# Overflow pass of the expert layer: place of the gate transposes on PE and ACT, and the order of PSUM banks for the eight combine products

A Trainium2 kernel in raw Bass, reviewed for correctness before it was run.

## The reference

~~~python
import math
import jax
import jax.numpy as jnp
from jax import lax
import numpy as np
D_MODEL = 1024
BATCH = 1
SEQ = 128
DEPTH = 2
DEC_BATCH = 1
DEC_SEQ = 256
PAST_LEN = 128
GRID_W = 64
N_MIXERS = 2
N_HY = (DEPTH + 1) // 2
N_RG = DEPTH // 2
HY_ORDER = 2
HY_SHORT = 3
FILTER_BANDS = 16
FILTER_EMB = 1 + 2 * FILTER_BANDS
FILTER_HIDDEN = 64
FILTER_EPS = 1e-6
MIN_DECAY = math.log(1e-2) / 0.3
MAX_DECAY = math.log(1e-2) / 1.5
D_RNN = D_MODEL
RG_BLOCK = 256
RG_NBLOCKS = D_RNN // RG_BLOCK
RG_CONV = 4
RG_C = 8.0
N_EXPERTS = 16
N_GROUPS = 4
EXPERTS_PER_GROUP = N_EXPERTS // N_GROUPS
TOP_K = 2
D_EXPERT = 1024
MOE_BLOCK = 128
NORM_EPS = 1e-6
kernel_name = 'hybrid_hyena_rglru_moe_diffusion_step'
def rms_norm(x, g):
    x32 = x.astype(jnp.float32)
    y = x32 * lax.rsqrt(jnp.mean(x32 * x32, axis=-1, keepdims=True) + NORM_EPS)
    return (y * g.astype(jnp.float32)).astype(x.dtype)
def depthwise_conv(x, w, b):
    width = w.shape[0]
    n = x.shape[-2]
    pad_l = (width - 1) // 2
    pad_r = width - 1 - pad_l
    xp = jnp.pad(x, [(0, 0)] * (x.ndim - 2) + [(pad_l, pad_r), (0, 0)])
    y = b
    for k in range(width):
        y = y + w[k] * xp[..., k:k + n, :]
    return y
def seq_conv(x, w, b, rows):
    if rows is None:
        return depthwise_conv(x, w, b)
    bsz, length, ch = x.shape
    y = depthwise_conv(x.reshape(bsz, rows, length // rows, ch), w, b)
    return y.reshape(bsz, length, ch)
def hyena_filter_spectrum(length, f_w1, f_b1, f_freq, f_w2, f_b2, f_w3):
    f32 = jnp.float32
    t = jnp.linspace(0.0, 1.0, length, dtype=f32)[:, None]
    w = (2.0 * math.pi / length) * jnp.arange(length, dtype=f32)[:, None]
    bands = jnp.linspace(1e-4, FILTER_BANDS - 1, FILTER_BANDS, dtype=f32)[None, :]
    z = jnp.concatenate([t, jnp.cos(bands * w), -jnp.sin(bands * w)], axis=-1)
    freq = f_freq.astype(f32)
    h = jnp.sin(freq * (z @ f_w1.astype(f32) + f_b1.astype(f32)))
    h = jnp.sin(freq * (h @ f_w2.astype(f32) + f_b2.astype(f32)))
    h = (h @ f_w3.astype(f32)).reshape(length, 2, HY_ORDER, D_MODEL)
    deltas = jnp.abs(jnp.linspace(MIN_DECAY, MAX_DECAY, D_MODEL, dtype=f32))
    h = h * jnp.exp(-t[:, :, None, None] * deltas)
    h_fwd = h[:, 0]
    h_bwd = h[1:, 1]
    norm = jnp.sum(jnp.abs(h_fwd), axis=0) + jnp.sum(jnp.abs(h_bwd), axis=0) + FILTER_EPS
    k = jnp.concatenate([h_fwd, jnp.zeros((1, HY_ORDER, D_MODEL), f32), h_bwd[::-1]], axis=0) / norm
    return jnp.fft.rfft(k, axis=0)
def long_conv(z, spec, skip):
    length = z.shape[1]
    zf = jnp.fft.rfft(z, n=2 * length, axis=1)
    y = jnp.fft.irfft(zf * spec[None], n=2 * length, axis=1)[:, :length]
    return y + z * skip.astype(jnp.float32)
def hyena_mixer(h, rows, w_in, b_in, conv_w, conv_b, f_w1, f_b1, f_freq, f_w2, f_b2, f_w3, f_skip,
                w_out, b_out):
    u = seq_conv(h @ w_in + b_in, conv_w, conv_b, rows).astype(jnp.float32)
    v, *gates = jnp.split(u, HY_ORDER + 1, axis=-1)
    spec = hyena_filter_spectrum(h.shape[1], f_w1, f_b1, f_freq, f_w2, f_b2, f_w3)
    z = v
    for n in range(HY_ORDER):
        z = gates[n] * long_conv(z, spec[:, n], f_skip[n])
    return z.astype(h.dtype) @ w_out + b_out
def linear_scan(a, b, h0, reverse):
    if reverse:
        a, b = jnp.flip(a, axis=1), jnp.flip(b, axis=1)
    b = b.at[:, 0].add(a[:, 0] * h0)
    def combine(left, right):
        return right[0] * left[0], right[0] * left[1] + right[1]
    _, hs = lax.associative_scan(combine, (a, b), axis=1)
    return jnp.flip(hs, axis=1) if reverse else hs
def rglru_mixer(h, h0, rows, w_in, b_in, conv_w, conv_b, wa, ba, wx, bx, lam, w_out, b_out):
    f32 = jnp.float32
    gate_br, rec = jnp.split(h @ w_in + b_in, 2, axis=-1)
    rec = seq_conv(rec, conv_w, conv_b, rows).astype(f32)
    bsz, length, _ = rec.shape
    rec_blk = rec.reshape(bsz, length, RG_NBLOCKS, RG_BLOCK)
    def block_linear(wblk, bias):
        y = jnp.einsum('blnc,ncd->blnd', rec_blk, wblk.astype(f32))
        return y.reshape(bsz, length, D_RNN) + bias.astype(f32)
    scans = []
    for d in range(2):
        r_gate = jax.nn.sigmoid(block_linear(wa[d], ba[d]))
        i_gate = jax.nn.sigmoid(block_linear(wx[d], bx[d]))
        log_a = -RG_C * r_gate * jax.nn.softplus(-lam[d].astype(f32))
        b = jnp.sqrt(-jnp.expm1(2.0 * log_a)) * (i_gate * rec)
        scans.append(linear_scan(jnp.exp(log_a), b, h0[:, d].astype(f32), reverse=(d == 1)))
    y = (scans[0] + scans[1]) * jax.nn.gelu(gate_br.astype(f32))
    return y.astype(h.dtype) @ w_out + b_out, scans[0], scans[1]
def moe_ffn(h, router_w, router_bias, w1, w3, w2):
    bsz, length, dim = h.shape
    n_tok = bsz * length
    xf = h.reshape(n_tok, dim)
    scores = jax.nn.softmax((xf @ router_w).astype(jnp.float32), axis=-1)
    sel = scores + router_bias.astype(jnp.float32)
    group_score = lax.top_k(sel.reshape(n_tok, N_GROUPS, EXPERTS_PER_GROUP), TOP_K)[0].sum(-1)
    best_group = jnp.argmax(group_score, axis=-1)
    in_group = (jnp.arange(N_EXPERTS) // EXPERTS_PER_GROUP)[None, :] == best_group[:, None]
    _, idx = lax.top_k(jnp.where(in_group, sel, -jnp.inf), TOP_K)
    gates = jnp.take_along_axis(scores, idx, axis=-1)
    gates = gates / jnp.sum(gates, axis=-1, keepdims=True)
    n_assign = n_tok * TOP_K
    flat_e = idx.reshape(-1).astype(jnp.int32)
    order = jnp.argsort(flat_e)
    sorted_e = flat_e[order]
    tok = (order // TOP_K).astype(jnp.int32)
    counts = jnp.zeros((N_EXPERTS,), jnp.int32).at[flat_e].add(1)
    padded = (counts + MOE_BLOCK - 1) // MOE_BLOCK * MOE_BLOCK
    pad_end = jnp.cumsum(padded)
    pad_start = pad_end - padded
    start = jnp.cumsum(counts) - counts
    dest = pad_start[sorted_e] + jnp.arange(n_assign, dtype=jnp.int32) - start[sorted_e]
    n_blocks = -(-n_assign // MOE_BLOCK) + N_EXPERTS
    slot_tok = jnp.full((n_blocks * MOE_BLOCK,), n_tok, jnp.int32).at[dest].set(tok)
    x_pad = jnp.concatenate([xf, jnp.zeros((1, dim), xf.dtype)], axis=0)
    xb = x_pad[slot_tok].reshape(n_blocks, MOE_BLOCK, dim)
    block_start = jnp.arange(n_blocks, dtype=jnp.int32) * MOE_BLOCK
    block_e = jnp.minimum(jnp.searchsorted(pad_end, block_start, side='right'), N_EXPERTS - 1)
    def expert_block(args):
        xblk, e = args
        return (jax.nn.silu(xblk @ w1[e]) * (xblk @ w3[e])) @ w2[e]
    yb = lax.map(expert_block, (xb, block_e)).reshape(n_blocks * MOE_BLOCK, dim)
    y_assign = yb[dest] * gates.reshape(-1)[order][:, None].astype(yb.dtype)
    out = jax.ops.segment_sum(y_assign, tok, num_segments=n_tok)
    return out.reshape(bsz, length, dim)
def run_stream(x, cond, h0_all, rows, collect_state, p):
    silu_c = jax.nn.silu(cond)
    finals = []
    for i in range(DEPTH):
        mod = (silu_c @ p['ada_w'][i] + p['ada_b'][i])[:, None, :]
        sh1, sc1, g1, sh2, sc2, g2 = jnp.split(mod, 6, axis=-1)
        h = rms_norm(x, p['norm_mix'][i]) * (1 + sc1) + sh1
        j = i // N_MIXERS
        if i % N_MIXERS == 0:
            m = hyena_mixer(h, rows, p['hy_w_in'][j], p['hy_b_in'][j], p['hy_conv_w'][j],
                            p['hy_conv_b'][j], p['hy_f_w1'][j], p['hy_f_b1'][j], p['hy_f_freq'][j],
                            p['hy_f_w2'][j], p['hy_f_b2'][j], p['hy_f_w3'][j], p['hy_f_skip'][j],
                            p['hy_w_out'][j], p['hy_b_out'][j])
        else:
            m, h_fwd, h_bwd = rglru_mixer(h, h0_all[:, j], rows, p['rg_w_in'][j], p['rg_b_in'][j],
                                          p['rg_conv_w'][j], p['rg_conv_b'][j], p['rg_wa'][j],
                                          p['rg_ba'][j], p['rg_wx'][j], p['rg_bx'][j],
                                          p['rg_lambda'][j], p['rg_w_out'][j], p['rg_b_out'][j])
            if collect_state:
                finals.append(jnp.stack([h_fwd[:, -1], h_bwd[:, 0]], axis=1))
        x = x + g1 * m
        h = rms_norm(x, p['norm_moe'][i]) * (1 + sc2) + sh2
        x = x + g2 * moe_ffn(h, p['router_w'], p['router_bias'], p['moe_w1'][i], p['moe_w3'][i],
                             p['moe_w2'][i])
    y = rms_norm(x, p['norm_final'])
    if collect_state:
        return y, jnp.stack(finals, axis=1).astype(x.dtype)
    return y
def setup_inputs(seed: int = 0) -> dict:
    key = jax.random.key(seed)
    ks = iter(jax.random.split(key, 64))
    f32 = jnp.float32
    D = D_MODEL
    def nrm(shape, scale):
        return jax.random.normal(next(ks), shape, f32) * scale
    lam_u = jax.random.uniform(next(ks), (N_RG, 2, D_RNN), f32, 0.9, 0.999)
    lam_a = lam_u ** (1.0 / RG_C)
    return {
        'x_prompt': nrm((BATCH, SEQ, D), 1.0),
        'x_sample': nrm((DEC_BATCH, DEC_SEQ, D), 1.0),
        'state_rglru': nrm((DEC_BATCH, N_RG, 2, D_RNN), 0.5),
        'c': nrm((DEC_BATCH, D), 1.0),
        'c_ctx': nrm((D,), 1.0),
        'ada_w': nrm((DEPTH, D, 6 * D), 0.5 * D ** -0.5),
        'ada_b': nrm((DEPTH, 6 * D), 0.02),
        'norm_mix': 1.0 + nrm((DEPTH, D), 0.05),
        'norm_moe': 1.0 + nrm((DEPTH, D), 0.05),
        'norm_final': 1.0 + nrm((D,), 0.05),
        'hy_w_in': nrm((N_HY, D, (HY_ORDER + 1) * D), D ** -0.5),
        'hy_b_in': nrm((N_HY, (HY_ORDER + 1) * D), 0.02),
        'hy_conv_w': nrm((N_HY, HY_SHORT, (HY_ORDER + 1) * D), HY_SHORT ** -0.5),
        'hy_conv_b': nrm((N_HY, (HY_ORDER + 1) * D), 0.02),
        'hy_f_w1': nrm((N_HY, FILTER_EMB, FILTER_HIDDEN), FILTER_EMB ** -0.5),
        'hy_f_b1': nrm((N_HY, FILTER_HIDDEN), 0.1),
        'hy_f_freq': 1.0 + nrm((N_HY, FILTER_HIDDEN), 0.1),
        'hy_f_w2': nrm((N_HY, FILTER_HIDDEN, FILTER_HIDDEN), FILTER_HIDDEN ** -0.5),
        'hy_f_b2': nrm((N_HY, FILTER_HIDDEN), 0.1),
        'hy_f_w3': nrm((N_HY, FILTER_HIDDEN, 2 * HY_ORDER * D), FILTER_HIDDEN ** -0.5),
        'hy_f_skip': nrm((N_HY, HY_ORDER, D), 0.5),
        'hy_w_out': nrm((N_HY, D, D), D ** -0.5),
        'hy_b_out': nrm((N_HY, D), 0.02),
        'rg_w_in': nrm((N_RG, D, 2 * D_RNN), D ** -0.5),
        'rg_b_in': nrm((N_RG, 2 * D_RNN), 0.02),
        'rg_conv_w': nrm((N_RG, RG_CONV, D_RNN), RG_CONV ** -0.5),
        'rg_conv_b': nrm((N_RG, D_RNN), 0.02),
        'rg_wa': nrm((N_RG, 2, RG_NBLOCKS, RG_BLOCK, RG_BLOCK), RG_BLOCK ** -0.5),
        'rg_ba': nrm((N_RG, 2, D_RNN), 0.1),
        'rg_wx': nrm((N_RG, 2, RG_NBLOCKS, RG_BLOCK, RG_BLOCK), RG_BLOCK ** -0.5),
        'rg_bx': nrm((N_RG, 2, D_RNN), 0.1),
        'rg_lambda': jnp.log(lam_a) - jnp.log1p(-lam_a),
        'rg_w_out': nrm((N_RG, D_RNN, D), D_RNN ** -0.5),
        'rg_b_out': nrm((N_RG, D), 0.02),
        'router_w': nrm((D, N_EXPERTS), D ** -0.5),
        'router_bias': nrm((N_EXPERTS,), 0.01),
        'moe_w1': nrm((DEPTH, N_EXPERTS, D, D_EXPERT), D ** -0.5),
        'moe_w3': nrm((DEPTH, N_EXPERTS, D, D_EXPERT), D ** -0.5),
        'moe_w2': nrm((DEPTH, N_EXPERTS, D_EXPERT, D), D_EXPERT ** -0.5),
    }
def reference(x_prompt, x_sample, state_rglru, c, c_ctx, ada_w, ada_b, norm_mix, norm_moe,
              norm_final, hy_w_in, hy_b_in, hy_conv_w, hy_conv_b, hy_f_w1, hy_f_b1, hy_f_freq,
              hy_f_w2, hy_f_b2, hy_f_w3, hy_f_skip, hy_w_out, hy_b_out, rg_w_in, rg_b_in,
              rg_conv_w, rg_conv_b, rg_wa, rg_ba, rg_wx, rg_bx, rg_lambda, rg_w_out, rg_b_out,
              router_w, router_bias, moe_w1, moe_w3, moe_w2):
    p = dict(ada_w=ada_w, ada_b=ada_b, norm_mix=norm_mix, norm_moe=norm_moe, norm_final=norm_final,
             hy_w_in=hy_w_in, hy_b_in=hy_b_in, hy_conv_w=hy_conv_w, hy_conv_b=hy_conv_b,
             hy_f_w1=hy_f_w1, hy_f_b1=hy_f_b1, hy_f_freq=hy_f_freq, hy_f_w2=hy_f_w2,
             hy_f_b2=hy_f_b2, hy_f_w3=hy_f_w3, hy_f_skip=hy_f_skip, hy_w_out=hy_w_out,
             hy_b_out=hy_b_out, rg_w_in=rg_w_in, rg_b_in=rg_b_in, rg_conv_w=rg_conv_w,
             rg_conv_b=rg_conv_b, rg_wa=rg_wa, rg_ba=rg_ba, rg_wx=rg_wx, rg_bx=rg_bx,
             rg_lambda=rg_lambda, rg_w_out=rg_w_out, rg_b_out=rg_b_out, router_w=router_w,
             router_bias=router_bias, moe_w1=moe_w1, moe_w3=moe_w3, moe_w2=moe_w2)
    ctx_h0 = jnp.zeros((x_prompt.shape[0], N_RG, 2, D_RNN), x_prompt.dtype)
    y_prompt, new_state_rglru = run_stream(x_prompt, c_ctx[None, :], ctx_h0, None, True, p)
    rows = x_sample.shape[1] // GRID_W
    y_sample = run_stream(x_sample, c, state_rglru, rows, False, p)
    return (y_prompt, y_sample, new_state_rglru)
_drawn_inputs = setup_inputs
def setup_inputs(seed=0):
    import zlib
    import numpy as np
    out = dict(_drawn_inputs(seed))
    spreads = {}
    factors = {'hy_b_in': 3.042,
     'hy_conv_b': 6.264,
     'hy_f_freq': 3.79,
     'hy_b_out': 2.677,
     'rg_ba': 3.978,
     'rg_b_out': 8.0}
    for name, (base, spread) in spreads.items():
        noise = np.random.default_rng([zlib.crc32(name.encode()), seed]).standard_normal(out[name].shape)
        drawn = base * np.exp(spread * noise) if base else spread * noise
        out[name] = jnp.asarray(drawn.astype(out[name].dtype))
    for name, factor in factors.items():
        out[name] = (out[name] * factor).astype(out[name].dtype)
    return out
~~~

## The kernel before

This version passed the check below.

Parts that the change does not touch are left out, as marked.

~~~python
from contextlib import ExitStack
import collections
import math
import numpy as np
import concourse.bass as bass
from concourse import mybir
F32 = mybir.dt.float32
BF16 = mybir.dt.bfloat16
I32 = mybir.dt.int32
ALU = mybir.AluOpType
ACT = mybir.ActivationFunctionType
AX = mybir.AxisListType.X
P = 128
D = 1024
KD = D // P
CTX, LAT, GRID = 128, 256, 64
N = CTX + LAT
NT = N // P
TILES = ((0,), (1, 2))
HALF = 512
LAYERS, NE, NG = 2, 16, 4
SLOTS = 10
UNROLL = 2
WORDS = 4096
EPS = 1e-6
BIG = 1e30
SH1, SC1, G1, SH2, SC2, G2 = range(6)
BASE = 64
EXTRA = 32
NX = (N - BASE) // EXTRA
_COLS = [("ident", P), ("earlier_rows", P // 2), ("all_rows", P // 2), ("ones", 32), ("iota_base", BASE), ("iota_extra", EXTRA), ("limits", NX), ("desc", NE)]
_HYENA_COLS = [("fwd_lat", 2 * LAT), ("fwd_ctx", CTX), ("inv_lat", 4 * LAT // 2), ("inv_ctx", CTX)]
COL, NCOL = {}, 0
# ... lines 34 to 36 left out
NKEPT = COL["fwd_lat"][0]
NEARLY = COL["ones"][1]
HB, HW, HCB = 0, 24, 96
SKIP, RB, RW, RCB, LAM = 0, 16, 32, 64, 72
BA, BX, ST, NMIX, NMOE = 0, 16, 32, 48, 64
ADAB, BO = 0, 96
FCOL, COND, RBIAS = 120, 88, 80
IN_ORDER = tuple(range(KD))
PAIRED = (0, 4, 1, 5, 2, 6, 3, 7)
NORM_ORDER = (IN_ORDER, IN_ORDER, PAIRED, IN_ORDER)
NORM_BANK = (0, 0, 2, 2)
def out_bank(l, dc):
    return (dc + 2) % 8 if l else dc
BY_ACT = 5
def filter_times(n):
    return np.arange(n) if n == CTX else np.concatenate([np.arange(0, n, 2), np.arange(1, n, 2)])
def constants():
# ... lines 54 to 62 left out
    put("iota_base", np.tile(np.arange(BASE), (P, 1)))
    put("iota_extra", np.tile(np.arange(EXTRA), (P, 1)))
    put("desc", np.tile(NE - np.arange(NE), (P, 1)))
    put("limits", np.tile(BASE + EXTRA * np.arange(NX), (P, 1)))
# ... lines 67 to 102 left out
PER = dict(sq=8, ss_mm=1, rms=1, rinv=1, rb_mm=1, nrm=8, hT_act=BY_ACT, hT_dve=KD - BY_ACT, ada_mm=12, o_mm=8, x_upd=8,
# ... lines 104 to 108 left out
MOE_RELEASE = ("w13_last", "w13_last", "w13_last", "w13_last", "w2_first", "w2_mm")
# ... lines 110 to 118 left out
ADDED, SPREAD, GATED, X_ADDED, X_BEGUN = 16, 8, 1, 9, 1
DVE_BASE_LINKS, DVE_EXTRA_LINKS = 3, 2
PIECE = 2048
ADA = LAYERS * 24
X_AT, A_AT, FIRST_AT = (0, 1), (2, 3, 14), (2, 3, 14, 7, 8, 9, 0, 1)
K_AT, W_AT = 4 * PIECE, 10 * PIECE
ACC_AT = 15 * PIECE
HYENA_AT = ACC_AT + NT * D
CT_AT = HYENA_AT + NCOL - NKEPT
UNITS = 4
# ... lines 129 to 177 left out
def program(nc, A, y_prompt, y_sample, new_state):
    where, (pool, pool_order, pool_count) = plan(), pool_plan()
    with ExitStack() as ctx:
        def sb(name, shape, dt=F32):
            return ctx.enter_context(nc.sbuf_tensor(name, shape, dt))
        sems = {}
        def S(name):
            if name not in sems:
                sems[name] = ctx.enter_context(nc.semaphore(name))
# ... lines 187 to 194 left out
        RG = sb("RG", [P, HALF])[:, :]
        MOD = sb("MOD", [P, LAYERS, 48, 2])
        MODA = sb("MODA", [P, 2 * LAYERS, KD, 2])
# ... lines 198 to 202 left out
        VT = sb("VT", [P, 4, P])
# ... lines 204 to 207 left out
        PS = ctx.enter_context(nc.psum_tensor("PS", [P, 8, HALF], F32))
# ... lines 209 to 267 left out
        Xpick = cut(misc, 1088, NT * EXTRA).rearrange("p (t r) -> p t r", t=NT)
        Xgpick = cut(misc, 1184, NT * P).rearrange("p (t r) -> p t r", t=NT)
        Xxg = cut(misc, 1568, 256)
        XxT = cut(misc, 1824, 256).rearrange("p (c m) -> p c m", m=P)
        XgpT = cut(misc, 2080, N)
        Xhid = cut(misc, 2464, 256)
        XhidT = cut(pre[:, :, :].rearrange("p a n -> p (a n)"), 0, 256).rearrange("p (c m) -> p c m", m=P)
# ... lines 275 to 395 left out
        def _(act):
# ... lines 397 to 399 left out
            act.dma_start(window, A["window"]).then_inc(S("win_in"), 16)
            act.dma_start(lags, A["lag"]).then_inc(S("lag_in"), 16)
            act.dma_start(cst[:, NEARLY:NKEPT], A["cst"][:, NEARLY:NKEPT]).then_inc(S("cst_in"), 16)
            act.dma_start(hyena_cst, A["cst"][:, NKEPT:NCOL]).then_inc(S("hyena_in"), 16)
            act.dma_start(rw[:, :, :], A["router_cols"]).then_inc(S("rw_in"), 16)
            act.wait_ge(S("v_in"), 16)
            a.activation(pre[:, 0, 0:16], cond, ACT.Sigmoid).then_inc(S("c_sig"), 1)
            def emptied(key, dst):
                u = pool[key][0]
                act.wait_ge(S("pl_mm"), u + 1)
                a.activation(dst, PS[:, 3 + u % 5, 0:dst.shape[1]], ACT.Copy).then_inc(S("pl_act"), 1)
            def argument(i, parts):
                act.wait_ge(S("f_mm"), i + 1)
                act.wait_ge(S("f_fb"), i + 1)
                a.activation(f_arg[0:parts, :], PS[0:parts, 1, 0:N], ACT.Identity, bias=f_bias[0:parts, :],
                             scale=fcols[0:parts, 1:2]).then_inc(S("f_arg"), 1)
            def sine(i, parts, dst):
                act.wait_ge(S("f_red"), i + 1)
                a.activation(dst, f_arg[0:parts, :], ACT.Sin).then_inc(S("f_sin"), 1)
            def squares(tag, ks, sem=None, value=0):
                for n, k in enumerate(ks):
                    if sem is not None:
                        act.wait_ge(S(sem), value + n)
                    a.activation(h_ch[:, k, :], xc[:, k, :], ACT.Square).then_inc(S("sq"), 1)
            argument(0, 64)
            sine(0, 64, f_h1)
            argument(1, P)
            sine(1, P, stack[:, 0, :])
            act.wait_ge(S("f_sin"), 2)
            a.activation(stack[0:64, 1, :], stack[0:64, 0, :], ACT.Copy)
            a.activation(stack[64:P, 1, :], stack[64:P, 0, :], ACT.Copy, scale=-1.0).then_inc(S("f_stack"), 1)
            def norm_root(tag):
                act.wait_ge(S("ss_mm"), tag + 1)
                a.activation(rs, PS[:, NORM_BANK[tag], 0:96], ACT.Sqrt, bias=eps, scale=1.0 / D).then_inc(S("rms"), 1)
            def modulate(tag):
                l = tag // 2
                sh = SH2 if tag % 2 else SH1
                act.wait_ge(S("modA"), tag + 1)
                for k in range(BY_ACT):
                    act.wait_ge(S("nrm"), before("nrm", tag) + k + 1)
                    for s, cs in streams:
                        ins = a.activation(hT3[:, k, cs], hT3[:, k, cs], ACT.Identity,
                                           bias=MOD[:, l, 8 * sh + k, s:s + 1], scale=MODA[:, tag, k, s:s + 1])
                    ins.then_inc(S("hT_act"), 1)
            def table(function):
                a.activation(small[:, 99:100], eps, function).then_inc(S("table"), 1)
            def norm(tag, sem, value):
                if tag:
                    table(ACT.Sqrt)
                squares(tag, NORM_ORDER[tag], sem, value)
                norm_root(tag)
                modulate(tag)
            def expert_layer(l):
                with act.Fori(0, NE // UNROLL) as group:
                    for r in range(UNROLL):
                        e = group * UNROLL + r
                        extra = act.value_load(counts_i[0:1, bass.ds(e, 1)], min_val=0, max_val=NX)
                        done = act.value_load(counts_i[0:1, NE:][0:1, bass.ds(e, 1)], min_val=0, max_val=2 * LAYERS * NX)
                        act.wait_ge(S("w1_mm"), before("w1_mm", l) + e + 1)
                        a.activation(hid, PS[:, 2, :], ACT.Sigmoid).then_inc(S("sig"), 1)
                        with act.If(extra > 0):
                            with act.Fori(0, extra) as j:
                                n = done + j
                                act.wait_ge(S("x_gpT_mm"), n + 1)
                                a.activation(XgpT, PS[:, 7, 0:N], ACT.Copy).then_inc(S("x_gpT"), 1)
                                act.wait_ge(S("x_xT_mm"), n + 1)
                                a.activation(XxT, PS[:, 1, 0:256].rearrange("p (c m) -> p c m", m=P), ACT.Copy) \
                                    .then_inc(S("x_xT"), 1)
                                act.wait_ge(S("x_w1_mm"), X_BEGUN + n + 1)
                                a.activation(Xhid, PS[:, 4, 0:256], ACT.Sigmoid).then_inc(S("x_sig"), 1)
                                act.wait_ge(S("x_hT_mm"), n + 1)
                                a.activation(XhidT, PS[:, 0, 0:256].rearrange("p (c m) -> p c m", m=P), ACT.Copy) \
                                    .then_inc(S("x_hT"), 1)
                        act.wait_ge(S("hidT_mm"), before("hidT_mm", l) + e + 1)
                        a.activation(hidT, PS[:, 2, :].rearrange("p (c m) -> p c m", m=P), ACT.Copy) \
                            .then_inc(S("hidT"), 1)
                        if r:
                            with act.If(group < NE // UNROLL - 1):
                                for i, bank in enumerate(TOKEN_BANKS):
                                    act.wait_ge(S("xT_mm"), before("xT_mm", l) + 2 * group + i + 3)
                                    a.activation(xT[:, i, :, :], PS[:, bank, :].rearrange("p (c m) -> p c m", m=P), ACT.Copy) \
                                        .then_inc(S("xT"), 1)
                        if r:
                            act.wait_ge(S("gpT_mm"), before("gpT_mm", l) + group + 1)
                            act.wait_ge(S("c_mm"), SPREAD + before("c_mm", l) + 8 * group)
                            a.activation(gpT, PS[:, 3, 0:N], ACT.Copy).then_inc(S("gpT"), 1)
            def spectrum(i):
                for ft in (0, 2):
                    for r in range(2):
                        emptied(("K", i, ft, r), spec[i][r][:, ft, :])
            def filter_abs(i):
                act.wait_ge(S("pl_dve"), pool["rows", i, NT - 1, 1][2])
                if i:
                    act.wait_ge(S("pl_mm"), pool["sums", i - 1][0] + 1)
                a.activation(fab, fb, ACT.Abs).then_inc(S("f_abs"), 1)
                a.activation(f_abs[i // 2], fa, ACT.Abs).then_inc(S("f_abs"), 1)
            def ada_rows(g):
                act.wait_ge(S("ada_mm"), 8 * g + 8)
                if g:
                    act.wait_ge(S("pl_mm"), pool["mod", g - 1][0] + 1)
                a.activation(RG, PS[:, 2, :], ACT.Copy).then_inc(S("rows_ev"), 1)
            def in_tile(ct):
                act.wait_ge(S("in_mm0"), ct + 1)
                if ct >= 2:
                    act.wait_ge(S("cv_done0"), ct - 1)
                a.activation(pre[:, ct % 2, :], PS[:, ct % 2, 0:N], ACT.Identity,
                             bias=VT[:, 0, HB + ct:HB + ct + 1]).then_inc(S("in_ev0"), 1)
                act.wait_ge(S("in_ev0"), ct + 1)
                dst = (acc_ch, h_ch, misc3)[ct // 8][:, ct % 8, :]
                a.activation(dst, pre[:, ct % 2, :], ACT.Identity, bias=VT[:, 0, HCB + ct:HCB + ct + 1],
                             scale=VT[:, 0, HW + 24 + ct:HW + 25 + ct]).then_inc(S("cv_mid0"), 1)
            def skip(i):
                n, hh = i // 2, i % 2
                act.wait_ge(S("pl_mm"), pool["z", i, NT - 1][0] + 1)
                for b in range(4):
                    ct = 4 * hh + b
                    a.activation(zf[hh][:, b, :], zf[hh][:, b, :], ACT.Copy,
                                 scale=half_skip[:, 8 * n + ct:8 * n + ct + 1]).then_inc(S("zs"), 1)
            def z_rows(i):
                for t in range(NT):
                    emptied(("z", i, t), z_tok[:, t, :])
            def mixer0():
                act.wait_ge(S("x_in"), 16)
                squares(0, NORM_ORDER[0])
                norm_root(0)
                filter_abs(0)
                spectrum(0)
                ada_rows(0)
                filter_abs(1)
                spectrum(1)
                modulate(0)
                for ct in range(24):
                    in_tile(ct)
                    if ct in (1, 3):
# ... lines 534 to 564 left out
            def gate_tiles(j):
                d, n = j % 2, j // 2
                R, I, E, Q = sets[j % 3]
# ... lines 568 to 622 left out
            for l in range(LAYERS):
# ... lines 624 to 629 left out
                def token_tile(i):
                    act.wait_ge(S("tok_mm"), before("tok_mm", l) + i + 1)
                    a.activation(h[:, i // 2, i % 2 * HALF:i % 2 * HALF + HALF].rearrange("p (k c) -> p k c", k=4),
                                 PS[:, 2 + i, :].rearrange("p (c k) -> p k c", k=4), ACT.Copy).then_inc(S("tok"), 1)
                table(ACT.Exp)
                act.wait_ge(S("rt_mm"), before("rt_mm", l) + 1)
                a.activation(pre[:, 0, :], PS[:, 0, 0:N], ACT.Copy).then_inc(S("rt_ev"), 1)
                token_tile(0)
                act.wait_ge(S("rt_max"), before("rt_max", l) + 1)
# ... lines 639 to 641 left out
                for i, bank in enumerate(TOKEN_BANKS):
                    act.wait_ge(S("xT_mm"), before("xT_mm", l) + i + 1)
                    a.activation(xT[:, i, :, :], PS[:, bank, :].rearrange("p (c m) -> p c m", m=P), ACT.Copy) \
                        .then_inc(S("xT"), 1)
                act.wait_ge(S("route"), before("route", l) + 1)
# ... lines 647 to 665 left out
        def _(pe):
            def mm(out, lhsT, rhs, start, stop):
                return nc.tensor.matmul(out, lhsT, rhs, start=start, stop=stop)
            def tr(out, in_):
                n = in_.shape[0]
                return nc.tensor.transpose(out, in_, ident[0:n, 0:n])
# ... lines 672 to 694 left out
            def mod_columns(g):
                bank = take(("mod", g))
                pe.wait_ge(S("rows_ev"), g + 1)
                for c in range(4):
                    last = tr(PS[:, bank, P * c:P * c + P], RG[:, P * c:P * c + P])
                last.then_inc(S("pl_mm"), 1)
            def filter_rows(i):
# ... lines 702 to 726 left out
            def z_rows(i):
                pe.wait_ge(S("fold"), i + 1)
                for t in range(NT):
                    bank = take(("z", i, t))
                    for b in range(4):
                        last = tr(PS[:, bank, P * b:P * b + P], zf[i % 2][:, b, P * t:P * t + P])
                    last.then_inc(S("pl_mm"), 1)
            def transform(i, *fts):
# ... lines 735 to 854 left out
            def mixer1():
# ... lines 856 to 905 left out
                pe.wait_ge(S("rec_out"), 1)
                tr(PS[0:16, 0, 0:P], state_cols).then_inc(S("st_mm"), 1)
                pe.wait_ge(S("y_mix"), 4)
                out_tiles(range(4), (6, 7))
                out_tiles((4, 5), range(KD))
                pe.wait_ge(S("st_ev"), 1)
                out_tiles((6, 7), range(KD))
            def token_tile(l, i):
                t, half = i // 2, i % 2
                for c in range(4):
                    last = tr(PS[:, 2 + i, P * c:P * c + P], hT3[:, 4 * half + c, P * t:P * t + P])
                last.then_inc(S("tok_mm"), 1)
            def router(l):
                pe.wait_ge(S("rw_in"), 16)
                for kk in range(2):
                    for j in range(4):
                        channel_ready(2 * l + 1, j + 4 * kk)
                        last = mm(PS[32 * j:32 * j + 32, 0, 0:N], rw[:, j + 4 * kk, :], hT3[:, j + 4 * kk, :],
                                  kk == 0, kk == 1)
                last.then_inc(S("rt_mm"), 1)
                token_tile(l, 0)
                pe.wait_ge(S("rt_ev"), before("rt_ev", l) + 1)
                for t in range(NT):
                    last = tr(PS[:, 1, P * t:P * t + P], pre[:, 0, P * t:P * t + P])
                last.then_inc(S("rt_mm"), 1)
                for i in range(1, 6):
                    token_tile(l, i)
                pe.wait_ge(S("rt_mask"), before("rt_mask", l) + 1)
                mask = e3(chosen[:, 0:3 * NE])
                mm(PS[:, 1, 0:4 * NE], earlier_rows, chosen, True, False)
                for u in range(NT):
                    out = PS[:, 1, NE * (u + 1):NE * (NT + 1)].rearrange("p (t e) -> p t e", e=NE)
                    last = mm(out, all_rows, mask[:, u:u + 1, :].broadcast_to([P, NT - u, NE]), False, u == NT - 1)
                last.then_inc(S("rt_mm"), 1)
                pe.wait_ge(S("tok"), before("tok", l + 1))
            def chunk(rows, c):
                return rows[:, 2 * P * (c // 2):2 * P * (c // 2) + 2 * P].rearrange("p (c j) -> p j c", j=2)[:, c % 2, :]
            def gather(l, bank, groups, picked, width):
                m = P // groups
                for t in range(NT):
                    for g in range(groups):
                        last = mm(PS[m * g:m * g + m, bank, 0:width], picked[:, t, :],
                                  h[:, t, width * g:width * g + width], t == 0, t == NT - 1)
                return last
            def tokens_of_two(i):
                for c in range(4):
                    at = HALF * i + P * c
                    for t in range(NT):
                        last = mm(PS[:, TOKEN_BANKS[i], P * c:P * c + P], h[:, t, at:at + P], pick[:, t, :],
                                  t == 0, t == NT - 1)
                last.then_inc(S("xT_mm"), 1)
            def weight(r, c):
                return ring[:, moe_slot(r, c), :].rearrange("p (k n) -> p k n", k=4)
            def expert_layer(l):
                def arrived(c, r, group):
                    slot = moe_slot(r, c)
                    use = where["moe", l, slot][1]
                    if c < 4:
                        pe.wait_ge(S(f"w_ready{slot}"), 16 * use + group * 16)
                    else:
                        pe.wait_ge(S(f"w_ready{slot}"), 16 * (use + r) + group * 32)
                def extra_pass(r, group, e, n):
                    m, width = EXTRA, 256
                    pe.wait_ge(S("x_pick"), n + e + (NE * l + 1))
                    pe.wait_ge(S("acc_done"), added(l, group, 8 * r))
                    pe.wait_ge(S("x_acc"), X_ADDED + 8 * n)
                    gather(l, 0, 4, Xpick, width).then_inc(S("x_G_mm"), 1)
                    for t in range(NT):
                        last = tr(PS[:, 7, P * t:P * t + P], Xgpick[:, t, :])
                    last.then_inc(S("x_gpT_mm"), 1)
                    pe.wait_ge(S("x_xg"), n + 1)
                    for c in range(2):
                        last = tr(PS[:, 1, P * c:P * c + P], Xxg[:, P * c:P * c + P])
                    last.then_inc(S("x_xT_mm"), 1)
                    pe.wait_ge(S("x_xT"), n + 1)
                    for b, at, done_sem in ((4, 0, "x_w1_mm"), (5, 2, "x_w13_mm")):
                        for k in range(KD):
                            for g in range(4):
                                last = mm(PS[m * g:m * g + m, b, 0:width], XxT[:, k % 2, m * (k // 2):m * (k // 2) + m],
                                          weight(r, at + k // 4)[:, k % 4, width * g:width * g + width], k == 0, k == KD - 1)
                        last.then_inc(S(done_sem), 1)
                    pe.wait_ge(S("x_hid"), n + 1)
                    for c in range(2):
                        last = tr(PS[:, 0, P * c:P * c + P], chunk(Xhid, c))
                    last.then_inc(S("x_hT_mm"), 1)
                    pe.wait_ge(S("x_hT"), n + 1)
                    for k in range(KD):
                        arrived(4 + k // 4, r, group)
                        for g in range(4):
                            last = mm(PS[m * g:m * g + m, 6, 0:width], XhidT[:, k % 2, m * (k // 2):m * (k // 2) + m],
                                      weight(r, 4 + k // 4)[:, k % 4, width * g:width * g + width], k == 0, k == KD - 1)
                    last.then_inc(S("x_w2_mm"), 1)
                    pe.wait_ge(S("x_yo"), n + 1)
                    pe.wait_ge(S("x_gpT"), n + 1)
                    pe.wait_ge(S("hid"), before("hid", l) + e + 1)
                    for k, bank in X_COMBINE:
                        g, kk = k // 2, k % 2
                        mm(PS[:, bank, 0:N], Xyo[m * g:m * g + m, P * kk:P * kk + P], XgpT[m * g:m * g + m, :],
                           True, True).then_inc(S("x_c_mm"), 1)
                pe.wait_ge(S("pick"), before("pick", l) + UNROLL)
                for i in range(2):
                    tokens_of_two(i)
                pe.wait_ge(S("route"), before("route", l) + 1)
                m = BASE
                def combine(k, bank):
                    g, c = k // 4, k % 4
                    mm(PS[:, bank, 0:N], yo[g][:, P * c:P * c + P], gpT, True, True).then_inc(S("c_mm"), 1)
                def passed(passes_done, bank):
                    at = [b for k, b in X_COMBINE].index(bank)
                    pe.wait_ge(S("x_acc"), X_ADDED - 8 + 8 * passes_done + at + 1)
                def spread(l, pair, passes_done, lo, hi):
                    for i in range(lo, hi):
                        bank = SPREAD_BANKS[i]
                        if i == 0:
                            pe.wait_ge(S("acc_done"), added(l, pair))
                        if bank in SPREAD_BANKS[:i]:
                            pe.wait_ge(S("acc_done"), added(l, pair, SPREAD_BANKS.index(bank) + 1))
                        else:
                            passed(passes_done, bank)
                        combine(COMBINE[i][0], bank)
                with pe.Fori(0, NE // UNROLL) as group:
                    for r in range(UNROLL):
                        e = group * UNROLL + r
                        extra = pe.value_load(counts_i[0:1, bass.ds(e, 1)], min_val=0, max_val=NX)
                        done = pe.value_load(counts_i[0:1, NE:][0:1, bass.ds(e, 1)], min_val=0, max_val=2 * LAYERS * NX)
                        for b, at, done_sem in ((2, 0, "w1_mm"), (3, 2, "w13_mm")):
                            for k in range(KD):
                                half = k // 4
                                c = at + half
                                if k % 4 == 0:
                                    if b == 2 and r == 0:
                                        pe.wait_ge(S("xT"), before("xT", l) + 2 * group + half + 1)
                                    arrived(c, r, group)
                                for g in range(2):
                                    last = mm(PS[m * g:m * g + m, b, :], xT[:, half, k % 4, m * r:m * r + m],
                                              weight(r, c)[:, k % 4, HALF * g:HALF * g + HALF], k == 0, k == KD - 1)
                            last.then_inc(S(done_sem), 1)
                        pe.wait_ge(S("yo"), GATED + before("yo", l) + e)
                        with pe.If(extra > 0):
                            with pe.Fori(0, extra) as j:
                                extra_pass(r, group, e, done + j)
                        if r:
                            with pe.If(group < NE // UNROLL - 1):
                                pe.wait_ge(S("pick"), before("pick", l) + e + 3)
                                passed(done + extra, TOKEN_BANKS[0])
# ... lines 1051 to 1056 left out
                        for c in range(4):
                            last = tr(PS[:, 2, P * c:P * c + P], chunk(hid, c))
                            if c == 0:
                                last.then_inc(S("w13_last"), 1)
                        last.then_inc(S("hidT_mm"), 1)
                        if r:
# ... lines 1063 to 1067 left out
                            for t in range(NT):
                                last = tr(PS[:, 3, P * t:P * t + P], gpick[:, t, :])
                            last.then_inc(S("gpT_mm"), 1)
                        else:
# ... lines 1072 to 1104 left out
            for i, (half, t) in enumerate(Y_ORDER):
                pe.wait_ge(S("acc_done"), added(LAYERS, 0) + 4 + 4 * half)
                bank = 2 + 2 * t + half
                for c in range(4):
                    last = tr(PS[:, bank, P * c:P * c + P], xc[:, 4 * half + c, P * t:P * t + P])
                last.then_inc(S("y_mm"), 1)
        @block.vector
        def _(dve):
# ... lines 1113 to 1379 left out
            def recurrence(j):
                d, n = j % 2, j // 2
                R, I, E, Q = sets[j % 3]
# ... lines 1383 to 1538 left out
            def expert_layer(l):
# ... lines 1540 to 1565 left out
                def extra_picks():
                    one_hot(Xpick, extra_iota, xcols[:, 0:3], None, EXTRA, "x_pickA")
                    one_hot(Xgpick, extra_iota, xcols[:, 0:3], xcols[:, 3:6], EXTRA, "x_pick")
                def extra_pass(group, r, e, n):
                    xch = Chain(dve, S("x_chain"), DVE_EXTRA_LINKS * n)
# ... lines 1571 to 1576 left out
                    dve.wait_ge(S("x_pick"), n + e + (NE * l + 1))
                    dve.wait_ge(S("x_gpT_mm"), n + 1)
                    xch.link(v.tensor_scalar(xcols[:, 0:3], xcols[:, 0:3], -float(EXTRA), None, ALU.add))
                    extra_picks()
# ... lines 1581 to 1583 left out
                    dve.wait_ge(S("x_acc"), X_ADDED + 8 * n)
                    for i, (k, bank) in enumerate(X_COMBINE):
                        dve.wait_ge(S("x_c_mm"), 8 * n + i + 1)
                        add_expert(l, k, bank).then_inc(S("x_acc"), 1)
# ... lines 1588 to 1592 left out
                    one_hot(pick[:, :, BASE * r:BASE * r + BASE], base_iota, column, None, BASE, "pick")
                count_extras(l)
                with dve.Fori(0, NE // UNROLL) as group:
                    for r in range(UNROLL):
                        e = group * UNROLL + r
                        ch = Chain(dve, S("moe_chain"), DVE_BASE_LINKS * (e + NE * l))
                        extra = dve.value_load(counts_i[0:1, bass.ds(e, 1)], min_val=0, max_val=NX)
                        done = dve.value_load(counts_i[0:1, NE:][0:1, bass.ds(e, 1)], min_val=0, max_val=2 * LAYERS * NX)
                        take(xcols[:, 0:3], rankm, e)
                        take(xcols[:, 3:6], gates, e)
                        take(cols[:, 0:3], rankm, e)
                        take(cols[:, 3:6], gates, e)
                        ch.link(take(pcols, rankm, e + 2))
                        ch.link(v.tensor_scalar(xcols[:, 0:3], xcols[:, 0:3], -float(BASE), None, ALU.add))
                        extra_picks()
                        dve.wait_ge(S("xT_mm"), before("xT_mm", l) + 2 * group + 2)
                        one_hot(pick[:, :, BASE * r:BASE * r + BASE], base_iota, pcols, None, BASE, "pick")
                        dve.wait_ge(S("sig"), before("sig", l) + e + 1)
                        ch.link(v.tensor_tensor(hid, hid, PS[:, 2, :], ALU.mult))
                        one_hot(gpick[:, :, BASE * r:BASE * r + BASE], base_iota, cols[:, 0:3], cols[:, 3:6], BASE,
                                "gpick")
                        dve.wait_ge(S("w13_mm"), before("w13_mm", l) + e + 1)
                        v.tensor_tensor(hid, hid, PS[:, 3, :], ALU.mult).then_inc(S("hid"), 1)
                        with dve.If(extra > 0):
                            with dve.Fori(0, extra) as j:
                                extra_pass(group, r, e, done + j)
                        if not r:
                            with dve.If(group > 0):
                                add_output(l, group, [(k, bank) for (k, _), bank in zip(COMBINE, SPREAD_BANKS)], done + extra)
                        dve.wait_ge(S("x_pick"), done + extra + e + (NE * l + 1))
                        dve.wait_ge(S("gpick"), before("gpick", l) + e + 1)
                        dve.wait_ge(S("w2_mm"), before("w2_mm", l) + e + 1)
                        dve.wait_ge(S("c_mm"), SPREAD + before("c_mm", l) + 8 * group)
                        for g in range(2):
                            last = v.tensor_copy(yo[g][BASE * r:BASE * r + BASE, :], PS[BASE * g:BASE * g + BASE, 6, :])
                        last.then_inc(S("yo"), 1)
                        assert ch.n == DVE_BASE_LINKS, ch.n
                add_output(l, NE // UNROLL, last_tiles(l))
            for l in range(LAYERS):
                if l == 0:
                    mixer0()
                else:
                    norm(2 * l)
                    mixer1()
                residual(l)
                norm(2 * l + 1)
                route(l)
                expert_layer(l)
            dve.wait_ge(S("y_sq"), 6)
            two = sumsq.rearrange("p (t h) -> p t h", h=2)
            link(v.tensor_tensor(rstd, two[:, :, 0], two[:, :, 1], ALU.add))
            v.tensor_scalar(rstd, rstd, 1.0 / D, EPS, ALU.mult, ALU.add).then_inc(S("y_var"), 1)
            dve.wait_ge(S("y_rms"), 1)
            link(v.reciprocal(rstd, rstd))
            dve.wait_ge(S("nf_in"), 16)
            for t in range(NT):
                v.scalar_tensor_tensor(h[:, t, :], PS[:, 2 + 2 * t:4 + 2 * t, :].rearrange("p b n -> p (b n)"),
                                       rstd[:, t:t + 1], nf, ALU.mult, ALU.mult).then_inc(S("y_out"), 1)
Z_ORDER = ((0, 0), (0, 1), (1, 0), (2, 0), (1, 1), (2, 1))
COMBINE = ((0, 2), (4, 3), (1, 4), (5, 5), (2, 7), (6, 0), (3, 6), (7, 1))
Y_ORDER = ((0, 0), (0, 1), (0, 2), (1, 0), (1, 1), (1, 2))
SPREAD_BANKS = (6, 4, 5, 7, 1, 0, 3, 4)
TOKEN_BANKS = (0, 5)
X_COMBINE = ((0, 6), (2, 4), (4, 0), (6, 5), (1, 7), (3, 1), (5, 2), (7, 3))
_INS = ["ada_w", "norm_final", "hy_w_in", "hy_f_w3", "hy_w_out", "rg_w_in", "rg_wa", "rg_wx", "rg_w_out", "moe_w1",
        "moe_w3", "moe_w2"]
_OUTS = [(1, CTX, D), (1, LAT, D), (1, 1, 2, D)]
def laid_out(inputs, features):
    vectors = np.zeros((4, P, P), np.float32)
    def put(block, at, a):
        rows = np.asarray(a, np.float32).reshape(-1, P)
        vectors[block, at:at + rows.shape[0]] = rows
    for block, at, name in ((0, HB, "hy_b_in"), (0, HW, "hy_conv_w"), (0, HCB, "hy_conv_b"), (1, SKIP, "hy_f_skip"),
                            (1, RB, "rg_b_in"), (1, RW, "rg_conv_w"), (1, RCB, "rg_conv_b"), (1, LAM, "rg_lambda"),
                            (2, BA, "rg_ba"), (2, BX, "rg_bx"), (2, ST, "state_rglru"), (2, NMIX, "norm_mix"),
                            (2, NMOE, "norm_moe"), (3, ADAB, "ada_b"), (3, BO, "hy_b_out"), (3, BO + 8, "rg_b_out"),
                            (1, COND, "c_ctx"), (1, COND + 8, "c")):
        put(block, at, inputs[name])
    for i, name in enumerate(("hy_f_b1", "hy_f_freq", "hy_f_b2")):
        vectors[0, FCOL + i] = np.tile(np.asarray(inputs[name]).reshape(-1), 2)
    vectors[2, RBIAS:RBIAS + NE] = np.asarray(inputs["router_bias"]).reshape(NE, 1)
    x = np.concatenate([np.asarray(inputs["x_prompt"])[0], np.asarray(inputs["x_sample"])[0]], 0)
    router = np.zeros((P, KD, 32), np.float32)
    router[:, :, 0:NE] = np.asarray(inputs["router_w"]).reshape(KD, P, NE).transpose(1, 0, 2)
    filter_in = np.zeros((64, 576), np.float32)
    filter_in[0:33, 0:N] = features
    filter_in[0:33, N:N + 64] = np.asarray(inputs["hy_f_w1"])[0]
    filter_in[:, N + 64:N + 192] = np.tile(np.asarray(inputs["hy_f_w2"])[0], (1, 2))
    return np.ascontiguousarray(vectors.transpose(2, 0, 1)), \
        np.ascontiguousarray(x.T.reshape(KD, P, N).transpose(1, 0, 2)), router, filter_in
def kernel(**inputs):
    import concourse.bacc as bacc
    from concourse.bass_utils import run_bass_kernel_spmd
    nc = bacc.Bacc("TRN2", target_bir_lowering=False, num_devices=1, dynamic_dma_scratch_size=1024)
    arrays = {name: np.ascontiguousarray(inputs[name]) for name in _INS}
    arrays["cst"], features, arrays["window"], arrays["lag"] = constants()
    arrays["vectors"], arrays["x"], arrays["router_cols"], arrays["filter_in"] = laid_out(inputs, features)
    A = {name: nc.dram_tensor(f"in_{name}", a.shape, F32, kind="ExternalInput").ap() for name, a in arrays.items()}
    outs = [nc.dram_tensor(f"out_{i}", shape, F32, kind="ExternalOutput").ap() for i, shape in enumerate(_OUTS)]
    program(nc, A, *outs)
    r = run_bass_kernel_spmd(nc, [{f"in_{n}": a for n, a in arrays.items()}], core_ids=[0])
    return tuple(r.results[0][f"out_{i}"] for i in range(len(_OUTS)))
~~~

## The change

An expert with more than 64 tokens runs extra passes of 32 tokens. The change moves the three transposes of `Xgpick` behind the w1 and w3 products, so that PE has work while ACT and DVE finish the gated hidden rows and the path to w1 gets shorter. ACT's copy of the result moves to match. The eight combine products take their PSUM banks in a new order, so that the banks the base path wants next (0 for tokens, 2 for the hidden transposes, 6 for w2 or the spread) are drained first.

~~~diff
--- before.py
+++ after.py
@@ -459,15 +459,15 @@
                         a.activation(hid, PS[:, 2, :], ACT.Sigmoid).then_inc(S("sig"), 1)
                         with act.If(extra > 0):
                             with act.Fori(0, extra) as j:
                                 n = done + j
-                                act.wait_ge(S("x_gpT_mm"), n + 1)
-                                a.activation(XgpT, PS[:, 7, 0:N], ACT.Copy).then_inc(S("x_gpT"), 1)
                                 act.wait_ge(S("x_xT_mm"), n + 1)
                                 a.activation(XxT, PS[:, 1, 0:256].rearrange("p (c m) -> p c m", m=P), ACT.Copy) \
                                     .then_inc(S("x_xT"), 1)
                                 act.wait_ge(S("x_w1_mm"), X_BEGUN + n + 1)
                                 a.activation(Xhid, PS[:, 4, 0:256], ACT.Sigmoid).then_inc(S("x_sig"), 1)
+                                act.wait_ge(S("x_gpT_mm"), n + 1)
+                                a.activation(XgpT, PS[:, 7, 0:N], ACT.Copy).then_inc(S("x_gpT"), 1)
                                 act.wait_ge(S("x_hT_mm"), n + 1)
                                 a.activation(XhidT, PS[:, 0, 0:256].rearrange("p (c m) -> p c m", m=P), ACT.Copy) \
                                     .then_inc(S("x_hT"), 1)
                         act.wait_ge(S("hidT_mm"), before("hidT_mm", l) + e + 1)
@@ -969,11 +969,8 @@
                     pe.wait_ge(S("x_pick"), n + e + (NE * l + 1))
                     pe.wait_ge(S("acc_done"), added(l, group, 8 * r))
                     pe.wait_ge(S("x_acc"), X_ADDED + 8 * n)
                     gather(l, 0, 4, Xpick, width).then_inc(S("x_G_mm"), 1)
-                    for t in range(NT):
-                        last = tr(PS[:, 7, P * t:P * t + P], Xgpick[:, t, :])
-                    last.then_inc(S("x_gpT_mm"), 1)
                     pe.wait_ge(S("x_xg"), n + 1)
                     for c in range(2):
                         last = tr(PS[:, 1, P * c:P * c + P], Xxg[:, P * c:P * c + P])
                     last.then_inc(S("x_xT_mm"), 1)
@@ -983,8 +980,11 @@
                             for g in range(4):
                                 last = mm(PS[m * g:m * g + m, b, 0:width], XxT[:, k % 2, m * (k // 2):m * (k // 2) + m],
                                           weight(r, at + k // 4)[:, k % 4, width * g:width * g + width], k == 0, k == KD - 1)
                         last.then_inc(S(done_sem), 1)
+                    for t in range(NT):
+                        last = tr(PS[:, 7, P * t:P * t + P], Xgpick[:, t, :])
+                    last.then_inc(S("x_gpT_mm"), 1)
                     pe.wait_ge(S("x_hid"), n + 1)
                     for c in range(2):
                         last = tr(PS[:, 0, P * c:P * c + P], chunk(Xhid, c))
                     last.then_inc(S("x_hT_mm"), 1)
@@ -1652,9 +1652,9 @@
 COMBINE = ((0, 2), (4, 3), (1, 4), (5, 5), (2, 7), (6, 0), (3, 6), (7, 1))
 Y_ORDER = ((0, 0), (0, 1), (0, 2), (1, 0), (1, 1), (1, 2))
 SPREAD_BANKS = (6, 4, 5, 7, 1, 0, 3, 4)
 TOKEN_BANKS = (0, 5)
-X_COMBINE = ((0, 6), (2, 4), (4, 0), (6, 5), (1, 7), (3, 1), (5, 2), (7, 3))
+X_COMBINE = ((0, 0), (2, 2), (4, 6), (6, 4), (1, 5), (3, 7), (5, 3), (7, 1))
 _INS = ["ada_w", "norm_final", "hy_w_in", "hy_f_w3", "hy_w_out", "rg_w_in", "rg_wa", "rg_wx", "rg_w_out", "moe_w1",
         "moe_w3", "moe_w2"]
 _OUTS = [(1, CTX, D), (1, LAT, D), (1, 1, 2, D)]
 def laid_out(inputs, features):
~~~

## The check

The check is the build for the chip, then a run in the instruction-level simulator with its race detector on. The run must end, and the outputs must be finite and agree with the reference within bounds. The ways it can end:

A. it passes
B. a data race: two accesses to the same memory (SBUF, PSUM or DRAM) that nothing orders, a PSUM bank conflict among them
C. a semaphore race: a wait that different increments can meet, or an increment or clear that is not ordered with a wait and can change what the wait sees
D. deadlock or hang: instructions wait on each other for ever, whether the build finds the cycle, the simulator stops, or the run times out
E. NaN or inf turns up in an output or on the way
F. wrong values: finite, but they differ from the reference by more than the check allows
G. a read of memory that was never written or still holds another tile's data, or an access out of bounds
H. the build refuses the kernel: no space, an operand or instruction that the hardware rules do not allow, or a check of the builder such as low-precision accumulation
I. the chip stops the program with an error

## The review, before the run

**Cycle check, one pass n.**
- PE now runs: gather (`x_G_mm`), wait `x_xg`, `x_xT_mm`, wait `x_xT`, `x_w1_mm`, `x_w13_mm`, `x_gpT_mm`, wait `x_hid`, `x_hT_mm`, wait `x_hT`, `x_w2_mm`, waits `x_yo`, `x_gpT`, `hid`, then the combines.
- ACT runs `x_xT`, `x_sig`, `x_gpT`, `x_hT`. Each waits on a PE event in PE's own order, and PE waits for `x_gpT` only before the combines.
- DVE waits `x_gpT_mm` before rebuilding the picks. PE reaches that increment needing only `x_xg` and `x_xT`. The six omitted DVE lines ahead of the wait fit the Xxg copy and the two Xhid products. A cycle would need the Xxg copy to come after the wait.
- Each semaphore with an `n + 1` threshold still gets one increment per pass, so every such threshold holds.

**SBUF reuse.**
- `Xgpick` and `Xpick`: DVE rewrites them only after `dve.wait_ge(S("x_gpT_mm"), n + 1)`. The gather precedes the transposes on PE, so both reads are covered. The last picks built for an expert are never read.
- `XgpT`: its new write follows this pass's transposes. Those follow `pe.wait_ge(S("x_acc"), X_ADDED + 8 * n)`, so the previous pass's combine reads are over.
- `XxT`, `Xhid` and `XhidT` keep their producers and waits.

**PSUM inside the pass.** The PSUM page of the Trainium skill says two engines must stay apart per bank and quadrant, disjoint addresses included, so every bank needs an ordering.
- Bank 7 transposes: the `tok` wait at the end of the router, and `acc_done` and the full `x_acc` wait at pass entry, cover old readers, and nothing else touches bank 7 before them.
- New order 0, 2, 6, 4, 5, 7, 3, 1: eight distinct banks.
- 0: read by ACT for XhidT, closed by `x_hT`.
- 2 and 3: read by ACT sigmoid and DVE, closed by `hid`.
- 6: closed by `x_yo`. 4 and 5: closed by `x_hid`. 7: closed by `x_gpT`. 1: closed by `x_xT`.
- Combines use `True, True`, so no partial sum depends on earlier contents.
- The k sequence 0, 2, 4, 6, 1, 3, 5, 7 is unchanged, and DVE iterates the same `X_COMBINE`. Each product therefore lands in the right feature chunk, and `x_c_mm` 8n+i+1 matches its bank.

**PSUM after the pass (least trusted).** Release is by position: `at = [b for k, b in X_COMBINE].index(bank)`, then `x_acc >= X_ADDED - 8 + 8 * passes_done + at + 1`.
- `passed` recomputes itself. Bank 0 moves from position 2 to 0, bank 5 from 3 to 4, bank 2 from 6 to 1, bank 6 from 0 to 2, bank 3 from 7 to 6, and bank 1 from 5 to 7.
- `spread` calls `passed` for the first use of each bank, so it is safe.
- The danger is an implied release. A wait for bank 2 used to mean seven adds were done, bank 6 included; now it means two. If base w2 (bank 6) leaned on that, group 0 with r = 0 is exposed, because no spread runs there.
- The old code also had to protect bank 3 for the next expert's w13, which comes before the `yo` wait. Bank 3 was last, so some r = 0 wait must have covered all eight adds or named bank 3. At position 6 that same wait still covers bank 6, if it stands before w2.
- For r = 1, a release of bank 3 is needed before the gpT transposes into it. It covers everything but bank 1.
- Bank 1's next uses are `spread` (`passed`), the next pass (full wait), and products that need `yo`, which DVE issues after all its adds.

**Numerics and build.** The operations, shapes and accumulation flags are the same. No allocation changes.

The remaining doubt is the omitted waits around the hidden transposes and w2.

A 0.75, B 0.13, C 0.02, D 0.05, E 0.01, F 0.02, G 0.01, H 0.005, I 0.005

Forecast: A

## The result

The version passed the check. It also gave the right result on a Trainium2 chip.

## An earlier try

An earlier version of this change deadlocked:

~~~text
DeadlockException: Deadlock detected!
simulate(): machine quiescent with 43 timeline(s) still parked — deadlock:
  core 0 I-1064: parked on SemWait { wait: SyncWait { sync_type: semaphore, id: 177, ant_name: Some("x_gpT_mm"), wait_mode: sem_ge_reg, wait_value: None, wait_reg: Some("Activation_tmp_1061") }, receive_overhead_ns: 8 }
  core 0 I-1066: parked on DeviceAcquire { device: Engine { engine: Activation, component: WAIT_STAGE }, role: OTHER, parts: DeviceParts { mask: 65535, mode: 0 } }
  core 0 I-1068: parked on DeviceAcquire { device: Engine { engine: Activation, component: WAIT_STAGE }, role: OTHER, parts: DeviceParts { mask: 65535, mode: 0 } }
  core 0 I-220: parked on SemWait { wait: SyncWait { sync_type: semaphore, id: 129, ant_name: Some("x_w1_mm"), wait_mode: sem_ge_reg, wait_value: None, wait_reg: Some("SP_tmp_217") }, receive_overhead_ns: 0 }
  core 0 I-3031: parked on DeviceAcquire { device: Engine { engine: PE, component: WAIT_STAGE }, role: OTHER, parts: DeviceParts { mask: 65535, mode: 0 } }
[cut]
~~~

From that version to this one:

~~~diff
--- before.py
+++ after.py
@@ -454,25 +454,25 @@
                     for r in range(UNROLL):
                         e = group * UNROLL + r
                         extra = act.value_load(counts_i[0:1, bass.ds(e, 1)], min_val=0, max_val=NX)
                         done = act.value_load(counts_i[0:1, NE:][0:1, bass.ds(e, 1)], min_val=0, max_val=2 * LAYERS * NX)
                         act.wait_ge(S("w1_mm"), before("w1_mm", l) + e + 1)
                         a.activation(hid, PS[:, 2, :], ACT.Sigmoid).then_inc(S("sig"), 1)
                         with act.If(extra > 0):
                             with act.Fori(0, extra) as j:
                                 n = done + j
-                                act.wait_ge(S("x_gpT_mm"), n + 1)
-                                a.activation(XgpT, PS[:, 7, 0:N], ACT.Copy).then_inc(S("x_gpT"), 1)
                                 act.wait_ge(S("x_xT_mm"), n + 1)
                                 a.activation(XxT, PS[:, 1, 0:256].rearrange("p (c m) -> p c m", m=P), ACT.Copy) \
                                     .then_inc(S("x_xT"), 1)
                                 act.wait_ge(S("x_w1_mm"), X_BEGUN + n + 1)
                                 a.activation(Xhid, PS[:, 4, 0:256], ACT.Sigmoid).then_inc(S("x_sig"), 1)
+                                act.wait_ge(S("x_gpT_mm"), n + 1)
+                                a.activation(XgpT, PS[:, 7, 0:N], ACT.Copy).then_inc(S("x_gpT"), 1)
                                 act.wait_ge(S("x_hT_mm"), n + 1)
                                 a.activation(XhidT, PS[:, 0, 0:256].rearrange("p (c m) -> p c m", m=P), ACT.Copy) \
                                     .then_inc(S("x_hT"), 1)
                         act.wait_ge(S("hidT_mm"), before("hidT_mm", l) + e + 1)
                         a.activation(hidT, PS[:, 2, :].rearrange("p (c m) -> p c m", m=P), ACT.Copy) \
                             .then_inc(S("hidT"), 1)
                         if r:
                             with act.If(group < NE // UNROLL - 1):
                                 for i, bank in enumerate(TOKEN_BANKS):
~~~

## Which parts matter

Each of these was run through the same check:

- the change without its part at lines 463 to 464 (from `act.wait_ge(S("x_gpT_mm"), n + 1)`) of the kernel before: deadlocked ("DeadlockException: Deadlock detected! / simulate(): machine quiescent with 43 timeline(s) still parked — deadlock: /   core 0 I-1064: parked on SemWait { wait: SyncWait { sync_type: semaphore, id: 177, ant_name: Some("x_gpT_mm"), wait_mode: sem_ge_reg, wait_value: None, wait_reg: Some("Activation_tmp_1061") }, receive_overhead_ns: 8 }")
- the change without its part at lines 470 to 470 (from `act.wait_ge(S("x_hT_mm"), n + 1)`) of the kernel before: deadlocked ("DeadlockException: Deadlock detected! / simulate(): machine quiescent with 8 timeline(s) still parked — deadlock: /   core 0 I-1076: parked on SemWait { wait: SyncWait { sync_type: semaphore, id: 182, ant_name: Some("hidT_mm"), wait_mode: sem_ge_reg, wait_value: None, wait_reg: Some("Activation_tmp_1048") }, receive_overhead_ns: 8 }")
- the change without its part at lines 973 to 975 (from `for t in range(NT):`) of the kernel before: failed with a data race ("PsumBankConflict: PSUM bank conflict (core 0): PE WRITE(PS) and the earlier Activation READ(PS) both use PSUM bank 7, partitions 0-31, and nothing orders them: the earlier instruction is Activation instruction #174 and engine PE is only synchronized with Activation instructions through #172. Two engines may not access one 2048-byte PSUM bank within the same 32-partition quadrant at the same time, reads included and whether or not their bytes overlap (here partitions 0-127 on Activation and 0-127 on PE): the bank is one single-ported RAM per partition and")

## Why

The riskiest place is the move of the three `Xgpick` transposes. It changes a chain that runs between PE and ACT.

**Wait order on ACT.** In the new code PE increments `x_xT_mm`, waits for `x_xT`, runs the w1 and w3 products, and only then increments `x_gpT_mm`. ACT now waits in the same order: `x_xT_mm`, `x_w1_mm`, `x_gpT_mm`, `x_hT_mm`. Each ACT wait is met by a PE increment that, of ACT's work in the pass, needs only steps that stand earlier on ACT; some also need DVE, as `x_xg` and `x_hid` show.

The earlier try kept ACT's old order, and the printed diff shows nothing else different. There ACT's wait for `x_gpT_mm` stood before the copy that increments `x_xT`. On PE, the wait for `x_xT` stood before the transposes that increment `x_gpT_mm`. So ACT waited for a later PE step while PE waited for a later ACT step. The report names I-1064 parked on `x_gpT_mm`. Leaving out only the removal of the old ACT lines printed the same I-1064 line, so a second copy at the right place does not help while the first one blocks. These reports also show that the extra-pass body is entered in the run.

**The copy must exist.** With the new ACT copy left out, nothing increments `x_gpT`. In code order PE's `pe.wait_ge(S("x_gpT"), n + 1)` comes before the combines, and the hidden transposes that increment `hidT_mm` come after the pass. ACT finishes its pass and parks on `hidT_mm`, as the report says. PE's own parked line is not in the printed text; the code puts PE at `x_gpT`.

**One set of transposes per pass.** With the old PE transposes kept as well, the run stopped on a conflict in bank 7 between PE's write and an earlier ACT read. The first set already meets `x_gpT_mm >= n + 1`, so ACT may read bank 7 while the second set writes it. Within the pass, the one ACT increment that PE waits for before that second set is `x_xT`, which comes before the `XgpT` copy. In the passing version the one set is ordered against old readers by `pe.wait_ge(S("x_acc"), X_ADDED + 8 * n)`, the `acc_done` wait and, for ACT's token tiles, the `tok` wait at the end of the router. The combine into bank 7 is ordered after ACT's read by the `x_gpT` wait.

**SBUF.** Inside a pass DVE rebuilds the picks after `dve.wait_ge(S("x_gpT_mm"), n + 1)`, and the increment it waits for follows both the gather and the transposes on PE. This wait is now met later. It stays free of a cycle only if the step that increments `x_xg` stands before it, in lines left out. The run that ended with extra passes supports this.

**Bank order.** The new `X_COMBINE` keeps the k sequence 0, 2, 4, 6, 1, 3, 5, 7 and uses eight distinct banks. DVE walks the same tuple, so `8 * n + i + 1` matches each product. `passed` looks up the position by bank: bank 0 now asks for `2 + 8 * passes_done`, the value after the last pass's first add. Bank 0's wait covered bank 5 in neither order (2 before 3, then 0 before 4).

**Not settled.** No run leaves out the `X_COMBINE` change alone, so its share is known only from the pass of the whole. The waits around the hidden transposes and base w2 are in lines left out. Which experts had extra passes is not shown either, so group 0 with r = 0 may not have been exercised. No run with other token counts per expert is shown.

## On a chip

The version also gave the right result on a Trainium2 chip, so for the inputs run there nothing about the result is left open. Other routings, with extra passes at other experts, are not shown; the PSUM page of the Trainium skill says that a bank collision raises an error and can return wrong data, so an untested release order would matter there.

## The review in hindsight

The forecast was right. The step that decided it was the cycle check: it listed PE's new order and ACT's order and noted that each ACT wait "waits on a PE event in PE's own order". That is exactly the property the earlier try lacked. The bank 7 item named a condition that matters, that nothing else touches the bank before the transposes: the run with two sets broke it and failed on that bank.

The review did not say what a slip in ACT's order would do, though that was the nearest failure. It put most of its doubt on B, around the release of banks after the pass, where no run isolates anything.

One step rests on lines left out: that the Xxg copy stands ahead of DVE's `x_gpT_mm` wait. The review marked it as a condition, and the run that ended supports it. By position, a wait for bank 3 covers bank 6 in the new order; that such a wait stands before base w2 is likewise an inference from the old order and remains unconfirmed by a separate run.

## What to carry to other kernels

When a producer step is moved on one engine, check where the wait for it stands on every in-order engine that has one (here ACT's had to move and DVE's stayed), and write the waits and increments of all these engines side by side. A wait left in its old place can stand before the increment that the moved producer now needs, which deadlocked here twice. A move must also remove the old copy: a duplicate producer raises the semaphore early, and the second write then met an unordered read of the same PSUM bank.
